# A change to a kernel

A Trainium2 kernel in raw Bass. Each change is traced through the code before it is run; then its result is given, and at the end why.

## The inputs

From the reference program:

~~~python
D_MODEL = 1024
BATCH = 1
SEQ = 256
DEPTH = 2
CTX_LEN = 256
GRID_W = 64
ROPE_BASE = 10000.0
NORM_EPS = 1e-6
LN_EPS = 1e-5
NEG_INF = -1e30
N_MOD = 9
FFN_RES = 0.5
D_FF = 2816
A_HEADS = 8
A_KV_HEADS = 2
A_HEAD_DIM = 64
A_WINDOW = 128
A_BLOCK = 128
B_CH = 512
B_KERNEL = 31
A_Q_W = A_HEADS * A_HEAD_DIM
A_KV_W = A_KV_HEADS * A_HEAD_DIM
AB_IN_W = A_Q_W + 2 * A_KV_W + 2 * B_CH
AB_OUT_W = A_Q_W + B_CH
C_HEADS = 8
C_Q_LORA = 256
C_KV_LORA = 256
C_NOPE = 128
C_ROPE = 64
C_V = 128
C_BLOCK = 128
kernel_name = "hybrid_prefix_dit_macaron_block"
_drawn_inputs = setup_inputs
def setup_inputs(seed: int = 0) -> dict:
    key = jax.random.key(seed)
    ks = jax.random.split(key, 32)
    f32 = jnp.float32
    n_even = (DEPTH + 1) // 2
    n_odd = DEPTH // 2
    def w(k, shape, fan_in, gain=1.0):
        return jax.random.normal(k, shape, f32) * (gain * fan_in ** -0.5)
    def ones_noise(k, shape):
        return 1.0 + 0.02 * jax.random.normal(k, shape, f32)
    def small(k, shape):
        return 0.02 * jax.random.normal(k, shape, f32)
    return {
        "x": jax.random.normal(ks[0], (BATCH, SEQ, D_MODEL), f32),
        "c": jax.random.normal(ks[1], (BATCH, D_MODEL), f32),
        "ctx": jax.random.normal(ks[2], (BATCH, CTX_LEN, D_MODEL), f32),
        "c_ctx": jax.random.normal(ks[3], (D_MODEL,), f32),
        "w_mod": w(ks[4], (DEPTH, D_MODEL, N_MOD * D_MODEL), D_MODEL, 0.5),
        "b_mod": small(ks[5], (DEPTH, N_MOD * D_MODEL)),
        "g_norm": ones_noise(ks[6], (DEPTH, 3, D_MODEL)),
        "ffn_w_in": w(ks[7], (DEPTH, 2, D_MODEL, 2 * D_FF), D_MODEL),
        "ffn_w_out": w(ks[8], (DEPTH, 2, D_FF, D_MODEL), D_FF),
        "ab_w_in": w(ks[9], (n_even, D_MODEL, AB_IN_W), D_MODEL),
        "a_sink": 0.5 * jax.random.normal(ks[10], (n_even, A_HEADS), f32),
        "b_w_dw": w(ks[11], (n_even, B_KERNEL, B_CH), B_KERNEL),
        "b_b_dw": small(ks[12], (n_even, B_CH)),
        "b_ln_g": ones_noise(ks[13], (n_even, B_CH)),
        "b_ln_b": small(ks[14], (n_even, B_CH)),
        "ab_w_out": w(ks[15], (n_even, AB_OUT_W, D_MODEL), AB_OUT_W),
        "c_w_dq": w(ks[16], (n_odd, D_MODEL, C_Q_LORA), D_MODEL),
        "c_g_q": ones_noise(ks[17], (n_odd, C_Q_LORA)),
        "c_w_uq": w(ks[18], (n_odd, C_Q_LORA, C_HEADS * (C_NOPE + C_ROPE)), C_Q_LORA),
        "c_w_dkv": w(ks[19], (n_odd, D_MODEL, C_KV_LORA + C_ROPE), D_MODEL),
        "c_g_kv": ones_noise(ks[20], (n_odd, C_KV_LORA)),
        "c_w_uk": w(ks[21], (n_odd, C_KV_LORA, C_HEADS * C_NOPE), C_KV_LORA),
        "c_w_uv": w(ks[22], (n_odd, C_KV_LORA, C_HEADS * C_V), C_KV_LORA),
        "c_w_o": w(ks[23], (n_odd, C_HEADS * C_V, D_MODEL), C_HEADS * C_V),
        "g_final": ones_noise(ks[24], (D_MODEL,)),
    }
def setup_inputs(seed=0):
    import zlib
    import numpy as np
    out = dict(_drawn_inputs(seed))
    spreads = {}
    factors = {'b_mod': 2.697,
     'g_norm': 8.0,
     'a_sink': 8.0,
     'b_b_dw': 28.725,
     'b_ln_g': 37.213,
     'b_ln_b': 41.964,
     'c_g_q': 8.0,
     'c_g_kv': 22.354,
     'g_final': 23.341}
    for name, (base, spread) in spreads.items():
        noise = np.random.default_rng([zlib.crc32(name.encode()), seed]).standard_normal(out[name].shape)
        drawn = base * np.exp(spread * noise) if base else spread * noise
        out[name] = __import__('jax').numpy.asarray(drawn.astype(out[name].dtype))
    for name, factor in factors.items():
        out[name] = (out[name] * factor).astype(out[name].dtype)
    return out
~~~

## The kernel

This version passes the check below. Parts that the changes do not touch are left out, as marked.

~~~python
from contextlib import ExitStack
import numpy as np
import concourse.bass as bass
from concourse import mybir
P = 128
D = 1024
DT = D // P
LAT, CTX = 256, 256
TOK = LAT + CTX
D_FF = 2816
GROUPS = (8, 8, 6)
SLAB = 2048
HALF = SLAB // 2
HEADS = 8
A_DIM, A_KV, B_CH, TAPS = 64, 2, 512, 31
CT = B_CH // P
PAD = TAPS // 2
NOPE, ROPE, C_V, LORA = 128, 64, 128, 256
N_MOD = 9
MODT = N_MOD * DT
GRID_W = 64
NORM_EPS, LN_EPS = 1e-6, 1e-5
NEG = -1e30
FFN_SLABS = sum(g + 4 for g in GROUPS)
# ... lines 25 to 28 left out
W_MLA = W_FFN2 + FFN_SLABS
# ... lines 30 to 39 left out
MOD_FIRST = 2 * DT
# ... lines 41 to 48 stand in the diff
for _name in NORMS:
    NORM_BASE[_name], CALL[_name] = _n, _c
# ... lines 51 to 60 left out
V_BDW = V_BMOD + 2 * MODT
V_LNG = V_BDW + CT
V_LNB = V_LNG + CT
V_GQ = V_LNB + CT
V_GKV = V_GQ + 2
V_SINK = V_GKV + 2
V_WDW = V_SINK + HEADS
N_VEC = V_WDW + CT * TAPS
C_ID, C_MASK, C_COS, C_SIN = 0, P, 3 * P, 3 * P + LAT
# ... lines 70 to 72 left out
def build(nc, tokens, cond, gain, cond_cols, vecs, consts, wmod, wstream, out):
    F32, F32R, I32 = mybir.dt.float32, mybir.dt.float32r, mybir.dt.int32
    ALU, ACT, AX = mybir.AluOpType, mybir.ActivationFunctionType, mybir.AxisListType
    ds = bass.ds
    with ExitStack() as ctx:
        def sb(name, shape, dt=F32, where=ctx):
            return where.enter_context(nc.sbuf_tensor(name, shape, dt))
        def sem(name):
            return ctx.enter_context(nc.semaphore(name))
        xT = sb("xT", [P, DT, TOK])
        a_hi = sb("a_hi", [P, DT, TOK], F32R)
        a_lo = sb("a_lo", [P, DT, TOK], F32R)
        h_hi = sb("h_hi", [P, 8, TOK], F32R)
        h_lo = sb("h_lo", [P, 8, TOK], F32R)
        raw = sb("raw", [P, 2, SLAB])
        w_hi = sb("w_hi", [P, 2, SLAB], F32R)
        w_lo = sb("w_lo", [P, 2, SLAB], F32R)
        with ExitStack() as wide:
            spare = sb("spare", [P, 2048], where=wide)
        latent_copies = sb("latent_copies", [P, 3, TOK])
        kr_even_hi = sb("kr_even_hi", [P, TOK], F32R)
        work = sb("work", [P, 4, TOK])
        with ExitStack() as norms:
            sq = sb("sq", [P, 2, TOK], where=norms)
            ss = sb("ss", [P, 2, TOK], where=norms)
# ... lines 98 to 103 left out
        ones = sb("ones", [P, P])
# ... lines 105 to 107 left out
        vec = sb("vec", [P, N_VEC])
# ... lines 109 to 114 left out
        scale = sb("scale", [P, 6, 2, DT])
# ... lines 116 to 118 left out
        smax = sb("smax", [P, 32])
        nmax = sb("nmax", [P, 32])
# ... lines 121 to 131 stand in the diff
            y_lo = sb("y_lo", [P, 2, LAT + 2 * PAD], F32R, where=padded)
        gate_rows = sb("gate_rows", [P, D + P])
# ... lines 134 to 143 left out
        q_hi = sb("q_hi", [P, 7, TOK], F32R)
        q_lo = sb("q_lo", [P, 7, TOK], F32R)
        l_hi = sb("l_hi", [P, 3, TOK], F32R)
        l_lo = sb("l_lo", [P, 3, TOK], F32R)
# ... lines 148 to 154 left out
        cos, sin = cst[:, C_COS:C_COS + LAT], cst[:, C_SIN:C_SIN + LAT]
        xn, full = work[:, 0:2], work[:, 2:4]
# ... lines 157 to 164 left out
        tanh_half = work[:, 3]
# ... lines 166 to 172 stand in the diff
        MOD_BANK = (4, 5)
        mod_rows_sb = ss[:, 1]
# ... lines 175 to 179 left out
        hi_ready = sem("hi_ready")
        lo_ready = sem("lo_ready")
        slab_done = sem("slab_done")
# ... lines 183 to 185 left out
        mod_cols = sem("mod_cols")
# ... lines 187 to 196 left out
        colsum = sem("colsum")
        rstd_ready = sem("rstd_ready")
        rstd_bc = sem("rstd_bc")
        xn_ready = sem("xn_ready")
        nhi_ready = sem("nhi_ready")
        normed = sem("normed")
# ... lines 203 to 225 left out
        step_done = sem("step_done")
        turned_done = sem("turned_done")
        rinv_ready = sem("rinv_ready")
# ... lines 229 to 235 stand in the diff
        scores_done = sem("scores_done")
        nmax_ready = sem("nmax_ready")
        exp_done = sem("exp_done")
# ... lines 239 to 250 left out
        stat_sq = sem("stat_sq")
        stat_add = sem("stat_add")
        stat_ready = sem("stat_ready")
        lat_copy = sem("lat_copy")
# ... lines 255 to 273 left out
        def half(v):
            return slice(v * LAT, (v + 1) * LAT)
# ... lines 276 to 287 left out
        def one_part(hi, lo, i):
            return [(slice(0, P), hi[:, i])], [(slice(0, P), hi[:, i], lo[:, i])]
        AB_PIECES = [(0, 4, (slab_done, W_AB + 1), True), (1, 5, (step_done, 1), False)]
        AB_PIECES += [(2 + t, t, (slab_done, W_AB + 2), True) for t in range(2)]
# ... lines 292 to 300 stand in the diff
            if ends is None:
                n_step += 1
# ... lines 303 to 336 stand in the diff
                found.append((h, qts, at))
                at += len(qts)
# ... lines 339 to 348 left out
        AB_UNITS = ab_units()
        MLA_UNITS = units([(h, ((qt, 0),)) for h in range(HEADS) for qt in range(2)])
# ... lines 351 to 447 left out
        def _(pool):
# ... lines 449 to 451 left out
            def split_lo(w, slot):
                pool.wait_ge(hi_ready, w + 1)
                pool.tensor_tensor(w_lo[:, slot], raw[:, slot], w_hi[:, slot].bitcast(F32),
                                   ALU.subtract).then_inc(lo_ready, 1)
# ... lines 456 to 487 left out
            pool.wait_ge(lo_ready, W_MLA + 2)
            pool.memset(kr_even_hi[HIGH].bitcast(F32), 0.0).then_inc(kr_zeros, 1)
# ... lines 490 to 496 stand in the diff
            def split_hi(w, slot, base, i=None):
                value = 16 * (base // 2 + 1)
                act.wait_ge(raw_loaded[slot], value if i is None else i * 16 + value)
                act.activation(w_hi[:, slot], raw[:, slot], ACT.Copy).then_inc(hi_ready, 1)
# ... lines 501 to 503 left out
            def norm_apply(name, tiles, emit):
                base = NORM_BASE[name]
                for k in range(tiles):
                    act.wait_ge(xn_ready, base + k + 1)
                    if k >= 2:
                        act.wait_ge(normed, base + k - 1)
                    emit(k)
# ... lines 511 to 551 left out
            def ffn(s, nt, tail):
                w, f, b = FFN_W[s], s * FFN_STEPS, B_FFN[s]
                for g, size in enumerate(GROUPS):
# ... lines 555 to 569 left out
                    with act.Fori(0, 3, 2) as i:
                        for j in range(2):
                            act.wait_ge(slab_done, i + (w + j + 1))
                            act.wait_ge(raw_loaded[(w + j) % 2], i * 8 + 16 * ((w + j + 2) // 2 + 1))
# ... lines 574 to 595 stand in the diff
                        u = u0 + i
                        act.wait_ge(nmax_ready, u + 1)
# ... lines 598 to 604 stand in the diff
                        if e >= 4:
                            act.wait_ge(pv_done, u0 // 2 + e // 2 - 1)
                        act.activation(pt_unit(pt_hi_buf, e, units[e][1]), pt_bank(e, units[e][1]),
                                       ACT.Copy).then_inc(pt_hi, 1)
                    if i >= 6 and i % 2 == 0:
# ... lines 610 to 617 stand in the diff
            act.wait_ge(gp_const, 2)
            act.activation(cpad[:, :, 0:2], ccol[:], ACT.Silu).then_inc(cond_ready, 1)
            for k in range(DT):
                act.wait_ge(in_tok[k // 2], 16)
                act.activation(first_sq(k), xT[:, k], ACT.Square).then_inc(sq_ready, 1)
# ... lines 623 to 767 left out
            def ln_emit(k):
                for dst in (full[:, k % 2], a_hi[:, 4 + k]):
                    last = act.activation(dst, xn[:, k % 2], ACT.Silu, bias=vec[:, V_LNB + k:V_LNB + k + 1],
                                          scale=vec[:, V_LNG + k:V_LNG + k + 1])
                last.then_inc(nhi_ready, 1)
            norm_apply("ln", CT, ln_emit)
            both_tail("ffn1", W_AB + 9, B_AB)
# ... lines 775 to 810 stand in the diff
                k0 = (lambda x: x) if i is None else (lambda x: x + i * 6)
# ... lines 812 to 853 left out
        def _(dve):
            count = [0]
            def link(ins):
                count[0] += 1
                ins.then_inc(chain, 1)
                dve.wait_ge(chain, count[0])
# ... lines 860 to 870 left out
            def finalize(layer, place, parts=("shift", "scale", "gate")):
                s = 3 * layer + place
                base = layer * MODT + place * 3 * DT
                def summed(dst, c):
                    b = vec[:, V_BMOD + base + c * DT:V_BMOD + base + (c + 1) * DT]
                    return dve.tensor_tensor(dst, modc[:, :, base + c * DT:base + (c + 1) * DT],
                                             b.unsqueeze(1).to_broadcast([P, 2, DT]), ALU.add)
                if "shift" in parts:
                    link(summed(shift[:, s], 0))
                if "scale" in parts:
                    link(summed(mtmp[:], 1))
                    g = vec[:, V_G + s * DT:V_G + (s + 1) * DT].unsqueeze(1).to_broadcast([P, 2, DT])
                    link(dve.scalar_tensor_tensor(out=scale[:, s], in0=mtmp[:], scalar=1.0, in1=g,
                                                  op0=ALU.add, op1=ALU.mult))
                if "gate" in parts:
                    link(summed(mtmp[:], 2))
                    link(dve.tensor_scalar(gate[:, s], mtmp[:], 1.0 if place == 1 else 0.5, None, ALU.mult))
# ... lines 888 to 894 left out
            def rsqrt(call, sums, c0, inv_n, eps):
                dve.wait_ge(colsum, call + 1)
                root(sums, c0, inv_n, eps)
# ... lines 898 to 922 left out
            def norm_apply(name, bank, tiles, nt, src, dst_hi, dst_lo):
                base = NORM_BASE[name]
                dve.wait_ge(rstd_bc, CALL[name] + 1)
                for k in range(tiles + 1):
                    if k < tiles:
                        dve.tensor_tensor(xn[:, k % 2, 0:nt], src(k), ps[bank][:, 0:nt],
                                          ALU.mult).then_inc(xn_ready, 1)
                    if k >= 1:
                        e = k - 1
                        dve.wait_ge(nhi_ready, base + e + 1)
                        dve.tensor_tensor(dst_lo(e), full[:, e % 2, 0:nt], dst_hi(e).bitcast(F32),
                                          ALU.subtract).then_inc(normed, 1)
# ... lines 935 to 1022 left out
            def split_lo(w, slot, i=None):
                dve.wait_ge(hi_ready, w + 1 if i is None else i + (w + 1))
                dve.tensor_tensor(w_lo[:, slot], raw[:, slot], w_hi[:, slot].bitcast(F32),
                                  ALU.subtract).then_inc(lo_ready, 1)
            def ffn(s, nt, tail, n0=0, finals=()):
# ... lines 1028 to 1034 left out
                for g, size in enumerate(GROUPS):
# ... lines 1036 to 1072 left out
                    if phase in mods:
                        n0 += 8
# ... lines 1075 to 1105 stand in the diff
            def dve_taps(first, last):
                for n in range(first, last):
                    c, tap = dve_tap(n)
                    sums, whole = tap_view(ps[LN_BANK][:]), tap_view(conv[:, c])
# ... lines 1110 to 1134 left out
            def ab_low(j):
                bank, tile, _, _ = AB_PIECES[j]
                dve.wait_ge(piece_hi, j + 1)
                dve.tensor_tensor(h_lo[:, tile], ps[bank][:], h_hi[:, tile].bitcast(F32),
                                  ALU.subtract).then_inc(piece_lo, 1)
            def glu(c):
                dve.wait_ge(glu_sig, c + 1)
                dve.wait_ge(slab_done, GLU_SLAB[c] + 1)
# ... lines 1143 to 1156 stand in the diff
                        b = slice(at, at + 1)
                        dve.wait_ge(exp_done, u0 + e + 1)
                        link(dve.reciprocal(rinv[:, b], den[:, b]))
                        if e >= 2:
                            dve.wait_ge(pt_done, u0 + e - 1)
                        dve.tensor_scalar(rdiag[:, e % 2], ident, rinv[:, b], None, ALU.mult).then_inc(rdiag_ready, 1)
                    if 3 <= i < len(units) + 3:
                        e = i - 3
                        qts = units[e][1]
# ... lines 1166 to 1232 left out
            for i in range(len(units) + 5):
# ... lines 1234 to 1304 left out
                if i == LN_UNIT + 5:
# ... lines 1306 to 1308 left out
                    dve.tensor_tensor(ss[:, 0], ss[:, 0], ss[:, 1], ALU.add).then_inc(stat_add, 1)
                if i == LN_UNIT + 6:
                    rsqrt(CALL["ln"], ps[LN_BANK][:, 0:4], 0, 1.0 / B_CH, LN_EPS)
            norm_apply("ln", LN_BANK, CT, TOK, lambda k: conv[:, k], lambda k: a_hi[:, 4 + k], lambda k: a_lo[:, 4 + k])
# ... lines 1313 to 1338 stand in the diff
            def last_low(r, i=None):
                dve.wait_ge(hi_ready, W_FFN3 + r + 1 if i is None else i * 6 + (W_FFN3 + r + 1))
                at = last_place(r)
                dve.tensor_tensor(low_slabs[at], raws[at], high_slabs[at].bitcast(F32), ALU.subtract).then_inc(lo_ready, 1)
# ... lines 1343 to 1393 left out
        def _(pe):
            def passes(dst, lhs_hi, lhs_lo, rhs_hi, rhs_lo, start, stop):
                pe.matmul(dst, lhs_lo, rhs_hi, start=start, stop=False, skip_group_check=True)
                pe.matmul(dst, lhs_hi, rhs_lo, start=False, stop=False, skip_group_check=True)
                return pe.matmul(dst, lhs_hi, rhs_hi, start=False, stop=stop, skip_group_check=True)
            def weights(slot, c0, n=P):
                return w_hi[:, slot, c0:c0 + n], w_lo[:, slot, c0:c0 + n]
# ... lines 1401 to 1450 left out
            def token_colsum(bank, sums, nt):
                for c in range(nt // P):
                    last = pe.matmul(ps[bank][:, c:c + 1], sums[:, c * P:(c + 1) * P], ones[:, 0:1],
                                     start=True, stop=True)
                last.then_inc(colsum, 1)
# ... lines 1456 to 1458 left out
            def token_spread(call, bank, c0, n):
                pe.wait_ge(rstd_ready, call + 1)
                for c in range(n):
                    last = pe.matmul(ps[bank][:, c * P:(c + 1) * P], ry[:, c0 + c:c0 + c + 1].to_broadcast([P, P]), ident,
                                     start=True, stop=True)
                last.then_inc(rstd_bc, 1)
# ... lines 1465 to 1528 left out
            def ffn(s, name, nt, tail):
                w, f, b = FFN_W[s], s * FFN_STEPS, B_FFN[s]
                for g, size in enumerate(GROUPS):
# ... lines 1532 to 1534 left out
                    with pe.Fori(0 if g else 2, size - 1, 2) as i:
                        for j in range(2):
# ... lines 1537 to 1548 left out
                            for t in range(2):
                                bank = ps[2 * p + t][:, 0:nt]
                                for k in range(DT):
                                    _, lo = weights(slot, t * HALF + k * P)
                                    last = pe.matmul(bank, lo, a_hi[:, k, 0:nt], start=False, stop=k == DT - 1,
                                                     skip_group_check=True)
# ... lines 1555 to 1562 left out
                    with pe.Fori(0, 3, 2) as i:
                        for j in range(2):
                            out_slab(b, (w + j) % 2, j, size, hidden_tile, nt, w, i, hidden if j == 0 else None)
# ... lines 1566 to 1584 stand in the diff
                            m = 4 * n + k
# ... lines 1586 to 1598 left out
                    if 2 <= i < len(units) + 2:
                        e = i - 2
# ... lines 1601 to 1606 stand in the diff
# ... lines 1607 to 1849 left out
            ffn(1, "ffn1", TOK, ffn_tail("ffn2"))
# ... lines 1851 to 1914 stand in the diff
# ... lines 1915 to 1918 left out
                return [(lo, a_hi[:, h]), (hi, a_lo[:, h]), (hi, a_hi[:, h]), (both, k_both), (both, k_hi[:])]
# ... lines 1920 to 1926 stand in the diff
# ... lines 1927 to 1997 left out
    slabs, at = [], 0
    for size in GROUPS:
        slabs.append(gate_up[:, at:at + size].transpose(1, 2, 0, 3).reshape(size, P, SLAB))
        part = w_out[:, :, at:at + size].reshape(4, 2, P, size * P).transpose(0, 2, 1, 3).reshape(4, P, 2 * size * P)
# ... lines 2002 to 2008 left out
    ins = _tiles(w_in, DT, P).reshape(2, n, P, HALF).transpose(1, 2, 0, 3).reshape(n, P, SLAB)
# ... lines 2010 to 2024 left out
    half, glu = aq // 2, 2 * P
# ... lines 2026 to 2029 left out
    ab = [_pairs(wab, DT), taps[:1], _pairs(wq[:, half:], DT), taps[1:], _pairs(ab_w_out, DT)]
# ... lines 2031 to 2033 left out
    kr = np.concatenate([c_w_dkv[:, LORA:], c_w_dkv[:, LORA:]], axis=1)
    kr = _tiles(kr, DT, P).reshape(P, HALF)
    mla = [_pairs(c_w_dq, DT), _pairs(c_w_dkv[:, :LORA], DT),
           np.concatenate([kr, uq[:, :HALF]], axis=1)[None], uq[:, HALF:][None],
           _tiles(c_w_uk, 2, P).transpose(1, 0, 2, 3).reshape(1, P, SLAB),
           c_w_uv.reshape(2, P, D).transpose(1, 0, 2).reshape(1, P, SLAB),
           _pairs(c_w_o, DT)]
# ... lines 2041 to 2051 left out
    half = ROPE // 2
# ... lines 2053 to 2056 left out
    sign = np.tile(np.concatenate([-np.ones(half // 2), np.ones(half // 2)]), 2)
    cos, sin = np.cos(ang).T, (np.sin(ang) * sign).T
# ... lines 2059 to 2096 left out
~~~

## The check

Each version is built for the chip and then run in the instruction-level simulator with its race detector on. The run must end, and the outputs must be finite and agree with the reference within bounds. A version can fail by a data race, a semaphore race, a deadlock, NaN or inf, wrong values, a read of memory that it has not written, or a refusal by the build. The simulator fills memory that was never written with NaN and refuses most reads of bytes that still belong to an earlier tile. The race detector takes semaphore waits and drains, with what follows from them, as order. Queue order serves between TensorE's matmuls and transposes, except in the row-tile case below; on another engine it does not order a compute instruction's write after an earlier compute instruction's read, whatever the distance. It also counts as data races, when nothing orders them, two engines on one PSUM bank and 32-partition quadrant, reads included; two matmuls from different row tiles of one tiling mode into one bank and quadrant; and two Pool instructions in which different Q7 cores both read or both write the same 16 partitions, the cores being counted from each operand's start partition. A wait on an engine's compute instruction covers its earlier compute instructions. Most reads of SBUF or PSUM bytes last written under another tensor's name are refused, padding included.

## Change 1, to the kernel above

~~~diff
--- before.py
+++ after.py
@@ -41,8 +41,8 @@
 WARM = 12
 MOD_STEPS = FFN_SLABS - 4
 MOD_PHASES = ((0, 1, 2, 3, 4), (0, 1, 2, 3, 4), (1,), ())
-NORMS = ("ffn0", "ab", "ln", "ffn1", "ffn2", "mla", "cq", "ckv", "ffn3", "final")
-NORM_TILES = {"ffn0": 2 * DT, "ab": 2 * DT, "ln": 4, "ffn1": 2 * DT, "ffn2": 2 * DT, "mla": 2 * DT, "cq": 2, "ckv": 2}
+NORMS = ("ffn0", "ab", "ln", "ffn1", "ffn2", "mla", "ckv", "ffn3", "final")
+NORM_TILES = {"ffn0": 2 * DT, "ab": 2 * DT, "ln": 4, "ffn1": 2 * DT, "ffn2": 2 * DT, "mla": 2 * DT, "ckv": 2}
 SPLIT = ("ab", "ffn1", "ffn2", "mla")
 NORM_BASE, CALL = {}, {}
 _n = _c = 0
@@ -121,11 +121,12 @@
         den = sb("den", [P, 32])
         masses = sb("masses", [P, 32, 2])
         rinv = sb("rinv", [P, 32])
-        rv = sb("rv", [P, 4])
-        ri = sb("ri", [P, 4], I32)
-        ry = sb("ry", [P, 4])
-        hv = sb("hv", [P, 4])
-        rt = sb("rt", [P, 4])
+        rv = sb("rv", [P, 6])
+        ri = sb("ri", [P, 6], I32)
+        q_scale = sb("q_scale", [P, 2, 2])
+        ry = sb("ry", [P, 6])
+        hv = sb("hv", [P, 6])
+        rt = sb("rt", [P, 6])
         squares = sb("squares", [P, 4])
         with ExitStack() as padded:
             y_hi = sb("y_hi", [P, 2, LAT + 2 * PAD], F32R, where=padded)
@@ -166,7 +167,8 @@
         MLA_PT = [(l_hi[:, 0:2], pt_hi1[:]), (l_lo[:, 0:2], pt_lo1[:])]
         ps = [ctx.enter_context(nc.psum_tensor(f"ps{i}", [P, 512], F32)) for i in range(8)]
         OUTB = 4
-        S_BANK, PT_BANK, O_BANK, NORM_BANK = (1, 4, 5), (6, 7), (0, 3), 6
+        S_BANK, PT_BANK, O_BANK, NORM_BANK = (4, 5, 1), (6, 7), (0, 3), 6
+        KV_BANK = 7
         AB_S_BANK, AB_O_BANK, LN_BANK = (0, 1), 2, 3
         GLU_BANKS = ((4, 5), (6, 7), (4, 5), (4, 5))
         HALF_BANK = (2, 4)
@@ -229,7 +231,7 @@
         spread_done = sem("spread_done")
         spread_copy = sem("spread_copy")
         o_scaled = sem("o_scaled")
-        rope_ctx = sem("rope_ctx")
+        cq_lo = sem("cq_lo")
         rope_full = sem("rope_full")
         piece_hi = sem("piece_hi")
         piece_lo = sem("piece_lo")
@@ -292,9 +294,10 @@
         AB_PIECES += [(4, 2, (step_done, 2), True), (4, 3, (slab_done, Q23 + 1), True)]
         N_AB = len(AB_PIECES)
         AB_TURN = (1, None, 2, 3, 4, 5)
-        MLA_STEPS = [[("kr", 0)], [("q", 0), ("q", 1)], [("q", 2), ("q", 3)], [("q", 4), ("q", 5)]]
-        MLA_STEPS += [[("kn", 2 * i), ("kn", 2 * i + 1)] for i in range(4)]
-        MLA_STEPS += [[("v", 2 * i), ("v", 2 * i + 1)] for i in range(4)]
+        MLA_STEPS = [(("kr", 0),), (("q", 0), ("q", 1)), (("q", 2), ("q", 3)), (("q", 4), ("q", 5))]
+        MLA_STEPS += [(("kn", 2 * i), ("kn", 2 * i + 1)) for i in range(4)]
+        MLA_STEPS += [(("v", 2 * i), ("v", 2 * i + 1)) for i in range(4)]
+        MLA_BANKS = ((6,), (0, 1), (4, 5), (0, 1), (4, 5), (2, 3), (6, 7), (4, 5), (2, 3), (0, 1), (6, 7), (2, 3))
         MLA_SIGNAL, n_step = [], 2
         for i in range(len(MLA_STEPS)):
             ends = {1: W_MLA + 3, 3: W_MLA + 4, 7: W_MLA + 5, 11: W_MLA + 6}.get(i)
@@ -303,34 +306,25 @@
                 MLA_SIGNAL.append((step_done, n_step))
             else:
                 MLA_SIGNAL.append((slab_done, ends))
-        MLA_PIECES, MLA_PIECES_BY = [], []
+        MLA_ORDER = [("q", n) for n in range(4)] + [("kr", 0), ("q", 4)] + [("kn", n) for n in range(4)]
+        MLA_ORDER += [("q", 5)] + [("kn", n) for n in range(4, 8)] + [("v", n) for n in range(8)]
+        MLA_PIECES = {}
         for i, parts in enumerate(MLA_STEPS):
             for t, (kind, n) in enumerate(parts):
-                bank = ps[2 * (i % 3) + t]
+                bank = ps[MLA_BANKS[i][t]]
                 if kind == "kr":
                     his = [(LOW, kr_even_hi[LOW]), (HIGH, kr_odd_hi[HIGH]), (LOW, kr_odd[LOW]), (HIGH, kr_even[HIGH])]
                     los = [(LOW, kr_even_hi[LOW], kr_even[LOW]), (HIGH, kr_odd_hi[HIGH], kr_odd[HIGH])]
-                    piece = (bank, his, los, ((0, LAT),), MLA_SIGNAL[i])
                 elif kind == "q" and n >= 4:
                     even, odd = q_hi[:, n], q_lo[:, n]
                     his = [(LOW, even[LOW]), (HIGH, odd[HIGH])]
                     los = [(LOW, even[LOW], even[HIGH]), (HIGH, odd[HIGH], odd[LOW])]
-                    piece = (bank, his, los, ((0, LAT), (LAT, TOK)), MLA_SIGNAL[i])
-                elif kind == "q":
-                    piece = (bank, *one_part(q_hi, q_lo, n), (), MLA_SIGNAL[i])
-                elif kind == "kn":
-                    piece = (bank, *one_part(a_hi, a_lo, n), (), MLA_SIGNAL[i])
                 else:
-                    piece = (bank, *one_part(h_hi, h_lo, n), (), MLA_SIGNAL[i])
-                MLA_PIECES.append(piece)
-            MLA_PIECES_BY.append(N_AB + len(MLA_PIECES))
-        ROPE_INDEX = {}
-        CTX_INDEX = {}
-        for j, p in enumerate(MLA_PIECES, N_AB):
-            if p[3]:
-                ROPE_INDEX[j] = len(ROPE_INDEX)
-                if len(p[3]) == 1:
-                    CTX_INDEX[j] = len(CTX_INDEX)
+                    his, los = one_part(*{"q": (q_hi, q_lo), "kn": (a_hi, a_lo), "v": (h_hi, h_lo)}[kind], n)
+                MLA_PIECES[kind, n] = (bank, his, los, MLA_SIGNAL[i])
+        TURNED = (("kr", 0), ("q", 4), ("q", 5))
+        def mla_evicted(kind, n):
+            return N_AB + MLA_ORDER.index((kind, n)) + 1
         def units(order):
             found, at = [], 0
             for h, qts in order:
@@ -490,7 +484,8 @@
             pool.wait_ge(kr_zeros, 1)
             pool.memset(kr_odd_hi[LOW].bitcast(F32), 0.0).then_inc(kr_zeros, 1)
             pool.wait_ge(kr_zeros, 2)
-            for w in range(W_MLA + 2, W_MLA + 8):
+            pool.wait_ge(lo_ready, W_MLA + 4)
+            for w in range(W_MLA + 4, W_MLA + 8):
                 split_lo(w, w % 2)
         @block.scalar
         def _(act):
@@ -574,22 +569,16 @@
                             act.activation(w_hi[:, (w + j) % 2], raw[:, (w + j) % 2],
                                            ACT.Copy).then_inc(hi_ready, 1)
                     w, b = w + 4, b + 4
-            def pieces(j, piece, base_wait=None):
-                src, his, _, runs, (s, value) = piece
-                act.wait_ge(s, value)
-                whole = src[:]
-                if runs:
-                    r = ROPE_INDEX[j]
-                    if len(runs) == 1:
-                        if j >= 2:
-                            act.wait_ge(piece_lo, j - 1)
-                        act.activation(full[:, r % 2, LAT:TOK], src[:, LAT:TOK], ACT.Copy).then_inc(rope_ctx, 1)
-                    act.wait_ge(rope_full, r + 1)
-                    whole = full[:, r % 2]
+            def piece_high(kind, n):
+                src, his, _, (s, value) = MLA_PIECES[kind, n]
+                if (kind, n) in TURNED:
+                    act.wait_ge(rope_full, TURNED.index((kind, n)) + 1)
+                else:
+                    act.wait_ge(s, value)
                 for rows, hi in his:
-                    last = act.activation(hi, whole[rows], ACT.Copy)
+                    last = act.activation(hi, src[rows], ACT.Copy)
                 last.then_inc(piece_hi, 1)
-            def attention(units, u0, factor, pt_hi_buf, out_to):
+            def attention(units, u0, pt_hi_buf, out_to, last_values):
                 for i in range(len(units) + 5):
                     if i < len(units):
                         h, qts, at = units[i]
@@ -598,7 +587,10 @@
                         if i >= 3:
                             act.wait_ge(pt_done, u - 2)
                         act.activation(probs[:, i % 3], ps[S_BANK[i % 3]][:], ACT.Exp, bias=nmax[:, at:at + 1],
-                                       scale=factor, accum_out=den[:, at:at + 1]).then_inc(exp_done, 1)
+                                       scale=q_scale[:, 0, qts[0][0]:qts[0][0] + 1],
+                                       accum_out=den[:, at:at + 1]).then_inc(exp_done, 1)
+                    if i == 0:
+                        last_values()
                     if 2 <= i < len(units) + 2:
                         e = i - 2
                         act.wait_ge(pt_done, u0 + e + 1)
@@ -610,8 +602,8 @@
                         p = (i - 6) // 2
                         act.wait_ge(pv_done, u0 // 2 + p + 1)
                         act.activation(out_to(a_hi, p), ps[O_BANK[p % 2]][:, 0:LAT], ACT.Copy).then_inc(ot_hi, 1)
-                    if i in (2, 5):
-                        n = i // 3
+                    if i in (5, 8):
+                        n = i // 3 - 1
                         act.wait_ge(gate_spread, n + 1)
                         act.activation(gate_row[:, n * 512:(n + 1) * 512], ps[2][:], ACT.Copy).then_inc(gate_copy, 1)
             act.wait_ge(in_cond, 16)
@@ -775,36 +767,45 @@
             ffn(1, TOK, lambda w, b: both_tail("ffn2", w, b))
             ffn(2, TOK, lambda w, b: both_tail("mla", w, b))
             w = W_MLA
-            for i, nt in ((0, LAT), (1, TOK)):
-                act.wait_ge(slab_done, w + i + 1)
-                for t in range(2):
-                    dst = latent_copies[:, 0, t * LAT:(t + 1) * LAT] if i == 0 else latent_copies[:, 1 + t]
-                    act.activation(dst, ps[2 * i + t][:, 0:nt], ACT.Copy).then_inc(lat_copy, 1)
-                    if i:
-                        act.wait_ge(stat_ready, 1)
-                    act.activation(sq[:, t, 0:nt], ps[2 * i + t][:, 0:nt], ACT.Square).then_inc(stat_sq, 1)
-                split_hi(w + i + 2, (w + i) % 2, w + i + 2)
-            def lora_emit(g, nt, dst):
-                def emit(k):
-                    gcol = vec[:, g + k:g + k + 1]
-                    act.activation(full[:, k % 2, 0:nt], xn[:, k % 2, 0:nt], ACT.Copy, scale=gcol)
-                    act.activation(dst(k), xn[:, k % 2, 0:nt], ACT.Copy, scale=gcol).then_inc(nhi_ready, 1)
-                return emit
-            norm_apply("cq", 2, lora_emit(V_GQ, LAT, lambda k: l_hi[:, 0, k * LAT:(k + 1) * LAT]))
-            def step_pieces(first, last):
-                for i in range(first, last):
-                    for j in range(MLA_PIECES_BY[i - 1] if i else N_AB, MLA_PIECES_BY[i]):
-                        pieces(j, MLA_PIECES[j - N_AB])
-                    if MLA_SIGNAL[i][0] is slab_done:
-                        x = MLA_SIGNAL[i][1] - 1
-                        split_hi(x + 2, x % 2, x + 2)
-            act.wait_ge(normed, NORM_BASE["cq"] + 2)
-            step_pieces(0, 2)
-            act.wait_ge(piece_lo, MLA_PIECES_BY[0])
-            norm_apply("ckv", 2, lora_emit(V_GKV, TOK, lambda k: l_hi[:, 1 + k]))
-            act.wait_ge(normed, NORM_BASE["ckv"] + 2)
-            step_pieces(2, len(MLA_STEPS))
-            attention(MLA_UNITS, len(AB_UNITS), (NOPE + ROPE) ** -0.5, MLA_PT[0], mla_out)
+            act.wait_ge(slab_done, w + 1)
+            split_hi(w + 2, w % 2, w + 2)
+            for t in range(2):
+                act.activation(l_hi[:, 0, half(t)], ps[t][:, 0:LAT], ACT.Copy,
+                               scale=vec[:, V_GQ + t:V_GQ + t + 1])
+                act.activation(sq[:, t, 0:LAT], ps[t][:, 0:LAT], ACT.Square).then_inc(stat_sq, 1)
+            act.wait_ge(slab_done, w + 2)
+            for t in range(2):
+                act.activation(work[:, t], ps[2 + t][:], ACT.Square).then_inc(stat_sq, 1)
+            split_hi(w + 3, (w + 1) % 2, w + 3)
+            for t in range(2):
+                act.activation(latent_copies[:, 1 + t], ps[2 + t][:], ACT.Copy,
+                               scale=vec[:, V_GKV + t:V_GKV + t + 1]).then_inc(lat_copy, 1)
+            piece_high("q", 0)
+            piece_high("q", 1)
+            for k in range(2):
+                act.wait_ge(xn_ready, NORM_BASE["ckv"] + k + 1)
+                act.activation(l_hi[:, 1 + k], ps[2 + k][:], ACT.Copy).then_inc(nhi_ready, 1)
+            split_hi(w + 4, w % 2, w + 4)
+            piece_high("q", 2)
+            piece_high("q", 3)
+            piece_high("kr", 0)
+            act.wait_ge(slab_done, w + 4)
+            split_hi(w + 5, (w + 1) % 2, w + 5)
+            piece_high("q", 4)
+            for n in range(4):
+                piece_high("kn", n)
+            piece_high("q", 5)
+            for n in range(4, 8):
+                piece_high("kn", n)
+            act.wait_ge(slab_done, w + 5)
+            split_hi(w + 6, w % 2, w + 6)
+            for n in range(6):
+                piece_high("v", n)
+            def last_values():
+                for n in (6, 7):
+                    piece_high("v", n)
+                split_hi(w + 7, (w + 1) % 2, w + 7)
+            attention(MLA_UNITS, len(AB_UNITS), MLA_PT[0], mla_out, last_values)
             lat_tail("ffn3", W_MLA + 6, B_MLA)
             f0 = 3 * FFN_STEPS
             def last_high(r, i=None):
@@ -1075,31 +1076,23 @@
                     phase += 1
                     w, b = w + 4, b + 4
                 return n0
-            def rotate(src, dst):
-                sw, t1, t2 = sq[:, 0, 0:LAT], sq[:, 0, LAT:TOK], sq[:, 1, 0:LAT]
-                dve.stream_shuffle(sw, src, [(i + 16) % 32 for i in range(32)])
-                link(dve.tensor_tensor(t1, src, cos, ALU.mult))
-                link(dve.tensor_tensor(t2, sw, sin, ALU.mult))
-                return dve.tensor_tensor(dst, t1, t2, ALU.add)
-            def pieces(j, piece):
-                src, _, los, runs, (s, value) = piece
+            def rotate(kind, n):
+                src, _, _, (s, value) = MLA_PIECES[kind, n]
                 dve.wait_ge(s, value)
-                if runs:
-                    r = ROPE_INDEX[j]
-                    if len(runs) == 1:
-                        dve.wait_ge(rope_ctx, CTX_INDEX[j] + 1)
-                    for n, (c0, c1) in enumerate(runs):
-                        ins = rotate(src[:, c0:c1], full[:, r % 2, c0:c1])
-                        if n == len(runs) - 1:
-                            ins.then_inc(rope_full, 1)
-                        else:
-                            link(ins)
-                    whole = full[:, r % 2]
+                if kind == "kr":
+                    src, t1, c, sn = src[:, 0:LAT], sq[:, 0, 0:LAT], cos, sin
                 else:
-                    whole = src[:]
-                dve.wait_ge(piece_hi, j + 1)
+                    src, t1 = tap_view(src[:]), tap_view(sq[:, 5 - n])
+                    c, sn = (x.unsqueeze(1).to_broadcast([P, 2, LAT]) for x in (cos, sin))
+                link(dve.tensor_tensor(t1, src, c, ALU.mult))
+                link(dve.stream_shuffle(src, src, [(i + 16) % 32 for i in range(32)]))
+                link(dve.tensor_tensor(src, src, sn, ALU.mult))
+                dve.tensor_tensor(src, src, t1, ALU.add).then_inc(rope_full, 1)
+            def piece_low(kind, n):
+                src, _, los, _ = MLA_PIECES[kind, n]
+                dve.wait_ge(piece_hi, mla_evicted(kind, n))
                 for rows, hi, lo in los:
-                    last = dve.tensor_tensor(lo, whole[rows], hi.bitcast(F32), ALU.subtract)
+                    last = dve.tensor_tensor(lo, src[rows], hi.bitcast(F32), ALU.subtract)
                 last.then_inc(piece_lo, 1)
             def tap_view(x):
                 return x.rearrange("p (v n) -> p v n", v=2)
@@ -1143,14 +1136,18 @@
                 dve.scalar_tensor_tensor(out=ypad[:, c, :, PAD:PAD + LAT], in0=tap_view(tanh_half), scalar=1.0,
                                          in1=tap_view(ps[GLU_BANKS[c][0]][:]), op0=ALU.add,
                                          op1=ALU.mult).then_inc(glu_done, 1)
-            def attention(units, u0, factor, pt_hi_buf, pt_lo_buf, out_to):
+            def attention(units, u0, pt_hi_buf, pt_lo_buf, out_to):
                 for i in range(len(units) + 6):
                     if i < len(units):
                         h, qts, at = units[i]
                         b = slice(at, at + 1)
                         dve.wait_ge(scores_done, u0 + i + 1)
                         link(dve.tensor_reduce(smax[:, b], ps[S_BANK[i % 3]][:], AX.X, ALU.max))
-                        dve.tensor_scalar(nmax[:, b], smax[:, b], -factor, None, ALU.mult).then_inc(nmax_ready, 1)
+                        dve.tensor_scalar(nmax[:, b], smax[:, b], q_scale[:, 1, qts[0][0]:qts[0][0] + 1], None,
+                                          ALU.mult).then_inc(nmax_ready, 1)
+                    if i == 0:
+                        for n in (6, 7):
+                            piece_low("v", n)
                     if 1 <= i < len(units) + 1:
                         e = i - 1
                         at = units[e][2]
@@ -1313,26 +1310,48 @@
             dve.wait_ge(lo_ready, W_AB + 11)
             both_tail(1, "ffn1", W_AB + 9, B_AB)
             n0 = ffn(1, TOK, lambda s, w, b: both_tail(s, "ffn2", w, b), n0, ((), (1, 0), (1, 1)))
-            n0 = ffn(2, TOK, lambda s, w, b: both_tail(s, "mla", w, b), n0)
+            n0 = ffn(2, TOK, lambda s, w, b: both_tail(s, "mla", w, b), n0, ((), (1, 2)))
             assert n0 == 2 * MODT
-            dve.wait_ge(mod_cols, 2 * MODT)
-            finalize(1, 2)
-            for i, nt in ((0, LAT), (1, TOK)):
-                dve.wait_ge(stat_sq, CT + 2 * i + 2)
-                dve.tensor_tensor(ss[:, i, 0:nt], sq[:, 0, 0:nt], sq[:, 1, 0:nt], ALU.add).then_inc(stat_ready, 1)
-            rsqrt(CALL["cq"], ps[NORM_BANK][:, 0:2], 0, 1.0 / LORA, NORM_EPS)
-            dve.wait_ge(lat_copy, 2)
-            norm_apply("cq", NORM_BANK, 2, LAT, lambda k: latent_copies[:, 0, k * LAT:(k + 1) * LAT],
-                       lambda k: l_hi[:, 0, k * LAT:(k + 1) * LAT], lambda k: l_lo[:, 0, k * LAT:(k + 1) * LAT])
-            rsqrt(CALL["ckv"], ps[NORM_BANK + 1][:, 0:4], 0, 1.0 / LORA, NORM_EPS)
-            for j in range(N_AB, MLA_PIECES_BY[1]):
-                pieces(j, MLA_PIECES[j - N_AB])
-            dve.wait_ge(lat_copy, 4)
-            norm_apply("ckv", NORM_BANK + 1, 2, TOK, lambda k: latent_copies[:, 1 + k],
-                       lambda k: l_hi[:, 1 + k], lambda k: l_lo[:, 1 + k])
-            for j in range(MLA_PIECES_BY[1], MLA_PIECES_BY[-1]):
-                pieces(j, MLA_PIECES[j - N_AB])
-            attention(MLA_UNITS, len(AB_UNITS), (NOPE + ROPE) ** -0.5, *MLA_PT, mla_out)
+            w = W_MLA
+            split_lo(w + 2, w % 2)
+            for t in range(2):
+                dve.wait_ge(stat_sq, CT + t + 1)
+                dve.scalar_tensor_tensor(out=l_lo[:, 0, half(t)], in0=ps[t][:, 0:LAT],
+                                         scalar=vec[:, V_GQ + t:V_GQ + t + 1], in1=l_hi[:, 0, half(t)].bitcast(F32),
+                                         op0=ALU.mult, op1=ALU.subtract).then_inc(cq_lo, 1)
+            dve.tensor_tensor(ss[:, 0, 0:LAT], sq[:, 0, 0:LAT], sq[:, 1, 0:LAT], ALU.add).then_inc(stat_ready, 1)
+            dve.wait_ge(stat_sq, CT + 4)
+            dve.tensor_tensor(ss[:, 1], work[:, 0], work[:, 1], ALU.add).then_inc(stat_ready, 1)
+            split_lo(w + 3, (w + 1) % 2)
+            rsqrt(CALL["ckv"], ps[KV_BANK][:, 0:6], 0, 1.0 / LORA, NORM_EPS)
+            rotate("kr", 0)
+            dve.wait_ge(rstd_bc, CALL["ckv"] + 1)
+            for k in range(2):
+                dve.wait_ge(lat_copy, k + 1)
+                dve.tensor_tensor(ps[2 + k][:], latent_copies[:, 1 + k], ps[KV_BANK][:], ALU.mult).then_inc(xn_ready, 1)
+            piece_low("q", 0)
+            piece_low("q", 1)
+            for k in range(2):
+                dve.wait_ge(nhi_ready, NORM_BASE["ckv"] + k + 1)
+                dve.tensor_tensor(l_lo[:, 1 + k], ps[2 + k][:], l_hi[:, 1 + k].bitcast(F32),
+                                  ALU.subtract).then_inc(normed, 1)
+            piece_low("q", 2)
+            piece_low("q", 3)
+            factor = (NOPE + ROPE) ** -0.5
+            for sign in range(2):
+                link(dve.tensor_scalar(q_scale[:, sign], ry[:, 4:6], -factor if sign else factor, None, ALU.mult))
+            rotate("q", 4)
+            piece_low("kr", 0)
+            piece_low("q", 4)
+            for n in range(4):
+                piece_low("kn", n)
+            rotate("q", 5)
+            piece_low("q", 5)
+            for n in range(4, 8):
+                piece_low("kn", n)
+            for n in range(6):
+                piece_low("v", n)
+            attention(MLA_UNITS, len(AB_UNITS), *MLA_PT, mla_out)
             dve.wait_ge(lo_ready, W_MLA + 8)
             lat_tail(4, "ffn3", W_MLA + 6, B_MLA)
             f0 = 3 * FFN_STEPS
@@ -1566,19 +1585,25 @@
                     w, b = w + 4, b + 4
             def ffn_tail(name):
                 return lambda w, b, size, inputs: both_tail(name, b, w, size, hidden_tile, inputs)
-            def attention(units, u0, chunks, v, pt_buf):
+            def attention(units, u0, chunks, v, pt_buf, last_values):
                 for i in range(len(units) + 5):
                     if i < len(units):
                         h, qts, _ = units[i]
                         if i >= 3:
                             pe.wait_ge(exp_done, u0 + i - 2)
+                        else:
+                            pe.wait_ge(piece_lo, mla_evicted(*(("kn", 7), ("kn", 7), ("v", 3))[i]))
                         parts = chunks(h, qts[0][0])
                         for n, (lhs, rhs) in enumerate(parts):
                             last = pe.matmul(ps[S_BANK[i % 3]][:], lhs, rhs, start=n == 0, stop=n == len(parts) - 1,
                                              skip_group_check=True)
                         last.then_inc(scores_done, 1)
-                    if i in (1, 4):
-                        n = i // 3
+                    if i == 0:
+                        last_values()
+                    if i == 3:
+                        pe.wait_ge(piece_lo, mla_evicted("v", 7))
+                    if i in (4, 7):
+                        n = i // 3 - 1
                         if n:
                             pe.wait_ge(gate_copy, n)
                         for k in range(4):
@@ -1601,6 +1626,8 @@
                         pe.wait_ge(rdiag_ready, e + 1)
                         if e >= 2:
                             pe.wait_ge(pt_lo, u0 + e - 1)
+                        else:
+                            pe.wait_ge(piece_lo, mla_evicted("v", 4 + e))
                         for k in range(TOK // P):
                             last = pe.matmul(ps[PT_BANK[e % 2]][:, k * P:(k + 1) * P],
                                              probs[:, e % 3, k * P:(k + 1) * P], rdiag[:, e % 2],
@@ -1851,64 +1878,81 @@
             ffn(2, "ffn2", TOK, ffn_tail("mla"))
             w = W_MLA
             head("mla", w)
-            pe.wait_ge(stat_ready, 1)
-            token_colsum(NORM_BANK, ss[:, 0], LAT)
+            slot = (w + 2) % 2
+            key_bank = ps[MLA_BANKS[0][0]]
+            pe.wait_ge(hi_ready, w + 3)
+            for k in range(DT):
+                for part in (a_hi, a_lo):
+                    pe.matmul(key_bank[:], w_hi[:, slot, k * P:(k + 1) * P], part[:, k],
+                              start=k == 0 and part is a_hi, stop=False, skip_group_check=True)
+            for n, (c0, tiles) in enumerate(((4, 2), (0, 4))):
+                pe.wait_ge(stat_ready, n + 1)
+                for c in range(tiles):
+                    last = pe.matmul(ps[KV_BANK][:, c0 + c:c0 + c + 1], ss[:, n, c * P:(c + 1) * P], ones[:, 0:1],
+                                     start=True, stop=True)
+            last.then_inc(colsum, 1)
             pe.wait_ge(lo_ready, w + 3)
-            pe.wait_ge(lat_copy, 2)
-            slot = (w + 2) % 2
             for k in range(DT):
-                last = passes(ps[0][:], *weights(slot, k * P), a_hi[:, k], a_lo[:, k], k == 0, k == DT - 1)
-            last.then_inc(step_done, 1)
-            token_spread(CALL["cq"], NORM_BANK, 0, 2)
-            pe.wait_ge(stat_ready, 2)
-            token_colsum(NORM_BANK + 1, ss[:, 1], TOK)
-            pe.wait_ge(normed, NORM_BASE["cq"] + 2)
-            pe.wait_ge(lat_copy, 4)
+                last = pe.matmul(key_bank[:], w_lo[:, slot, k * P:(k + 1) * P], a_hi[:, k],
+                                 start=False, stop=k == DT - 1, skip_group_check=True)
+            last.then_inc(MLA_SIGNAL[0][0], 1)
             def queries(i, slot, c0):
                 for t in range(4):
                     for k in range(2):
                         c = k * LAT
-                        last = passes(ps[2 * (i % 3) + t // 2][:, (t % 2) * LAT:(t % 2 + 1) * LAT],
+                        last = passes(ps[MLA_BANKS[i][t // 2]][:, (t % 2) * LAT:(t % 2 + 1) * LAT],
                                       *weights(slot, c0 + (2 * t + k) * P), l_hi[:, 0, c:c + LAT],
                                       l_lo[:, 0, c:c + LAT], k == 0, k == 1)
-                return last
-            def step(i, emit):
-                if i >= 3:
-                    pe.wait_ge(piece_lo, MLA_PIECES_BY[i - 3])
-                emit().then_inc(MLA_SIGNAL[i][0], 1)
-            step(1, lambda: queries(1, slot, HALF))
-            token_spread(CALL["ckv"], NORM_BANK + 1, 0, 4)
+                last.then_inc(MLA_SIGNAL[i][0], 1)
+            pe.wait_ge(cq_lo, 2)
+            queries(1, slot, HALF)
+            token_spread(CALL["ckv"], KV_BANK, 0, 4)
             pe.wait_ge(lo_ready, w + 4)
-            step(2, lambda: queries(2, (w + 3) % 2, 0))
-            step(3, lambda: queries(3, (w + 3) % 2, HALF))
+            queries(2, (w + 3) % 2, 0)
+            pe.wait_ge(piece_lo, mla_evicted("q", 1))
+            queries(3, (w + 3) % 2, HALF)
+            def nope_keys(i, parts):
+                for t in range(2):
+                    m = 2 * (i - 4) + t
+                    for part in parts:
+                        for k in range(2):
+                            lhs, rhs = (w_lo if part == 2 else w_hi), (l_lo if part == 1 else l_hi)
+                            c0 = (2 * m + k) * P
+                            last = pe.matmul(ps[MLA_BANKS[i][t]][:], lhs[:, (w + 4) % 2, c0:c0 + P], rhs[:, 1 + k],
+                                             start=part == 0 and k == 0, stop=part == 2 and k == 1, skip_group_check=True)
+                if 2 in parts:
+                    last.then_inc(MLA_SIGNAL[i][0], 1)
+            def values(i):
+                kt = i - 8
+                for t in range(2):
+                    for k in range(2):
+                        last = passes(ps[MLA_BANKS[i][t]][:], l_hi[:, 1 + k, kt * P:(kt + 1) * P],
+                                      l_lo[:, 1 + k, kt * P:(kt + 1) * P],
+                                      *weights((w + 5) % 2, k * D + t * 512, 512), k == 0, k == 1)
+                last.then_inc(MLA_SIGNAL[i][0], 1)
             pe.wait_ge(normed, NORM_BASE["ckv"] + 2)
+            pe.wait_ge(hi_ready, w + 5)
+            pe.wait_ge(piece_lo, mla_evicted("q", 3))
+            nope_keys(4, (0, 1))
+            nope_keys(5, (0, 1))
             pe.wait_ge(lo_ready, w + 5)
-            def nope_keys(i):
-                def emit():
-                    for t in range(2):
-                        m = 2 * (i - 4) + t
-                        for k in range(2):
-                            last = passes(ps[2 * (i % 3) + t][:], *weights((w + 4) % 2, (2 * m + k) * P),
-                                          l_hi[:, 1 + k], l_lo[:, 1 + k], k == 0, k == 1)
-                    return last
-                return emit
-            def values(i):
-                def emit():
-                    kt = i - 8
-                    for t in range(2):
-                        for k in range(2):
-                            last = passes(ps[2 * (i % 3) + t][:], l_hi[:, 1 + k, kt * P:(kt + 1) * P],
-                                          l_lo[:, 1 + k, kt * P:(kt + 1) * P],
-                                          *weights((w + 5) % 2, k * D + t * 512, 512), k == 0, k == 1)
-                    return last
-                return emit
-            for i in range(4, 8):
-                step(i, nope_keys(i))
+            nope_keys(4, (2,))
+            nope_keys(5, (2,))
+            pe.wait_ge(piece_lo, mla_evicted("kr", 0))
+            nope_keys(6, (0, 1, 2))
+            pe.wait_ge(piece_lo, mla_evicted("kn", 1))
+            nope_keys(7, (0, 1, 2))
             pe.wait_ge(lo_ready, w + 6)
-            for i in range(8, 12):
-                step(i, values(i))
-            pe.wait_ge(piece_lo, N_AB + len(MLA_PIECES))
+            pe.wait_ge(piece_lo, mla_evicted("kn", 3))
+            values(8)
+            pe.wait_ge(piece_lo, mla_evicted("q", 5))
+            values(9)
+            pe.wait_ge(piece_lo, mla_evicted("kn", 5))
+            values(10)
             pe.wait_ge(kr_zeros, 2)
+            def last_values():
+                pe.wait_ge(piece_lo, mla_evicted("v", 1))
+                values(11)
             def mla_chunks(h, qt):
                 n, c = h // 2, (h % 2) * LAT + qt * P
                 hi, lo = q_hi[:, n, c:c + P], q_lo[:, n, c:c + P]
@@ -1920,7 +1964,7 @@
             def mla_v(h, kt):
                 n, c = 2 * kt + h // 4, (h % 4) * C_V
                 return h_hi[:, n, c:c + C_V], h_lo[:, n, c:c + C_V]
-            attention(MLA_UNITS, len(AB_UNITS), mla_chunks, mla_v, MLA_PT)
+            attention(MLA_UNITS, len(AB_UNITS), mla_chunks, mla_v, MLA_PT, last_values)
             for j in range(4):
                 out_slab(B_MLA, (W_MLA + 6 + j) % 2, j, DT, lambda k, c: (a_hi[:, k, c], a_lo[:, k, c]), LAT, W_MLA + 6, None,
                          (lambda k: pe.wait_ge(ot_lo, AB_PAIRS + k + 1)) if j == 0 else None)
~~~

### Trace

1. The hunks, in order.
 - NORMS loses "cq", so the `NORM_BASE`/`CALL` numbers after it shift.
 - `rv`, `ri`, `ry`, `hv`, `rt` grow from 4 to 6 columns, and `q_scale` [P,2,2] is new.
 - `S_BANK` becomes (4,5,1), and `KV_BANK` = 7 is new.
 - Semaphore `cq_lo` replaces `rope_ctx`.
 - `MLA_BANKS`, `MLA_ORDER`, `MLA_PIECES`, `TURNED` and `mla_evicted` replace the rotation over banks 0..5.
 - Pool drops the low splits of slabs W_MLA+2 and +3; DVE takes them.
 - ACT: `piece_high`, attention scaled by `q_scale`, and a new MLA sequence.
 - DVE: in-place `rotate`, `piece_low`, a new sequence, and `finalize(1, 2)` moved into ffn 2.
 - PE: the matching sequence, per-bank waits, and the last value step inside attention.

2. Counters. The new ckv code makes two increments each of `xn_ready`, `nhi_ready` and `normed`, and one each of `colsum`, `rstd_ready` (through `rsqrt`) and `rstd_bc`. `NORM_TILES` has ckv 2, and it is one call. Bases and calls agree. `stat_sq` rises CT+1..CT+4 and DVE waits on CT+1, +2 and +4. `lat_copy` now rises to 2, and its waits are 1 and 2.

3. Piece order. `MLA_ORDER` is q0-3, kr, q4, kn0-3, q5, kn4-7, v0-7. ACT emits `piece_high` in that order, and DVE `piece_low` likewise, v6 and v7 inside attention at i=0. So `mla_evicted` names the right value: q0 is N_AB+1, kr N_AB+5, v7 N_AB+23.

4. `MLA_SIGNAL`: step 0 gives step_done 3, step 1 slab_done W_MLA+3, step 2 step_done 4, step 3 slab W_MLA+4, steps 4-6 step_done 5,6,7, step 7 slab +5, steps 8-10 step_done 8,9,10, step 11 slab +6. PE increments in that order; steps 4 and 5 finish with parts `(2,)` in order.

5. Could low splits from two engines disorder `lo_ready`? DVE does w+2 and w+3. Pool first runs `pool.wait_ge(lo_ready, W_MLA + 4)`. The old handoff wait at W_MLA+2 indicates that the increments just before it were DVE's own; the lines producing them are left out. Pool starts only after DVE's last, so this is ordered.

6. Slot reuse. Slab w+2 overwrites `w_hi` after slab_done w+1; w+3 after w+2; w+4 after q0's wait on slab_done w+3; w+5 after w+4; w+6 after w+5; w+7 after v6's wait on w+6. Each `w_lo` write follows `hi_ready`, hence the same wait. Closed.

7. The cq latents. ACT copies ps[t] to `l_hi`, then squares it and increments `stat_sq`. DVE waits on CT+t+1 before reading ps[t], so ACT is already on the other bank. The wait on the square covers the copy. PE writes banks 0,1 in `queries(1)` only after `cq_lo` 2, which follows both engines' reads. Closed.

8. ACT writes `work[:, t]`, which held `scaled` tiles in the mla norm. Its own earlier reads of those tiles led through `nhi_ready`, `normed`, PE and slab_done w+2, so the write is ordered.

9. Statistics. PE puts cq sums in bank 7 columns 4,5 and ckv sums in 0..3, and signals once. `rsqrt` reads 0:6, and all six columns are written. `token_spread` overwrites bank 7 after `rstd_ready`, which follows that read. Columns 4:6 of `ry` feed `q_scale`; the `rstd_bc` wait orders that read after the write of `ry`.

10. Scaling algebra. cq without its rstd passes linearly through W_uq and the rotation, so a score row lacks rstd of its query, which is the partition. Exp takes factor·rstd and `nmax` takes −factor·rstd; rstd is positive, so the maximum is preserved. The sums come from raw squares, before the gain. ckv keeps a real normalisation: raw·gain times the spread. Values agree.

11. `rotate`. kr: t1 = `sq[:, 0, 0:LAT]`, which DVE itself read for `ss`. Is that write after read open? `stat_ready` goes to PE colsum, and DVE's `colsum` wait precedes it. q4 uses `sq[:, 1]`, covered by the same path. q5 uses `sq[:, 0]`, last read by kr's add; that add's `rope_full` leads to ACT's `piece_hi`, awaited in `piece_low("kr", 0)`. Closed.

12. Operands of `rotate`: each `tensor_tensor` has one PSUM input and one SBUF input, within the PSUM page's limit of one tensor input from PSUM for VectorE. Outputs are fp32. The shuffle is in place on PSUM, same address in and out per element, after t1 is linked; for q4/q5 its view is three-dimensional with 512 contiguous floats. The Trainium skill does not say this is refused. A small doubt stays.

13. ckv. DVE writes ps[2+k] after `lat_copy` k+1, when ACT has finished that bank. ACT reads it after `xn_ready`, DVE reads again after `nhi_ready`. PE puts kn2,3 there after `normed` base+2. Closed.

14. Banks by step. q2,q3 take 4,5, idle since the norm. q4,q5 on 0,1 wait for q1. kn0,1 on 4,5 wait for q3. kn4,5 on 6,7 wait for kr; bank 7's spread was read by DVE before that. kn6,7 on 4,5 wait for kn1; v0,1 on 2,3 for kn3; v2,3 on 0,1 for q5; v4,5 on 6,7 for kn5; v6,7 on 2,3 for v1. No step enters a bank early.

15. Attention. Unit 0 on bank 4 and unit 1 on bank 5 wait for kn7; unit 2 on bank 1 waits for v3; transposes on 6 and 7 wait for v4 and v5. At i=3 PE waits for v7, before the gate spread into bank 2 at i=4; the placement of the first output product on bank 0 is left out, but it needs transposed probabilities first issued at i=2 and then evicted. ACT copies gates at 5 and 8, PE spreads at 4 and 7: n = 0, 1 on both.

16. `MLA_PT` lies in `l_hi[:, 0:2]`, while `values(11)` reads `l_hi[:, 1]`. Could the first eviction overwrite it? PE issues `values(11)` at i=0 and the transpose at i=2; matmuls complete in order per the TensorE page, and ACT waits on `pt_done`. Closed; the low half follows likewise.

17. Deadlock walk. PE i=0 scores, then waits for v1, already done by both others. ACT does v0-5, waits `nmax_ready`, exps, then v6, v7. DVE does v0-5, unit 0's maximum, then waits for v6. PE's `values(11)` needs neither. Earlier: ACT waits `xn_ready` after q1; DVE gives it before `piece_low("q", 0)`. PE's rstd wait precedes only work DVE does later. No cycle.

18. `finalize(1, 2)` now rides at index 1 of ffn 2, whose only mod phase is 1; ffn 1 passes finals in the same shape. Its wait is in left-out lines, and nothing printed contradicts it. The SBUF tensors grow by 56 bytes per partition in all, summed over their own sizes.

19. Forecast: no fault found. The riskiest new access is the P^T write into `l_hi` still read by the last value step, closed by `act.wait_ge(pt_done, u0 + e + 1)`. Residual doubt lies with the in-place shuffle and the hidden finalize wait. A pass is expected.

Verdict before the run: it passes the check (chance of passing: 80 in 100).

### Result

The version passed the check. It also gave the right result on a Trainium2 chip.

## Why change 1 passed

A near version failed with a data race:

~~~text
PsumBankConflict: PSUM bank conflict (core 0): DVE READ(ps0) and the earlier Activation READ(ps0) both use PSUM bank 0, partitions 0-31, and nothing orders them: the earlier instruction is Activation instruction #570 and engine DVE is only synchronized with Activation instructions through #568.
Prior Instruction I-1961 : ACT Activation out=[dt.float32@sq_set:[[1024, 128], [1, 256]]] in=[dt.float32@ps0_set:[[512, 128], [1, 256]], 0, 1, 0] func=ActivationFunctionType.Square  update:S[stat_sq]++1
[cut]
~~~

From that version to this one:

~~~diff
--- before.py
+++ after.py
@@ -232,5 +232,4 @@
         spread_copy = sem("spread_copy")
         o_scaled = sem("o_scaled")
-        cq_hi = sem("cq_hi")
         cq_lo = sem("cq_lo")
         rope_full = sem("rope_full")
@@ -773,6 +772,5 @@
             for t in range(2):
                 act.activation(l_hi[:, 0, half(t)], ps[t][:, 0:LAT], ACT.Copy,
-                               scale=vec[:, V_GQ + t:V_GQ + t + 1]).then_inc(cq_hi, 1)
-            for t in range(2):
+                               scale=vec[:, V_GQ + t:V_GQ + t + 1])
                 act.activation(sq[:, t, 0:LAT], ps[t][:, 0:LAT], ACT.Square).then_inc(stat_sq, 1)
             act.wait_ge(slab_done, w + 2)
@@ -1318,9 +1316,8 @@
             split_lo(w + 2, w % 2)
             for t in range(2):
-                dve.wait_ge(cq_hi, t + 1)
+                dve.wait_ge(stat_sq, CT + t + 1)
                 dve.scalar_tensor_tensor(out=l_lo[:, 0, half(t)], in0=ps[t][:, 0:LAT],
                                          scalar=vec[:, V_GQ + t:V_GQ + t + 1], in1=l_hi[:, 0, half(t)].bitcast(F32),
                                          op0=ALU.mult, op1=ALU.subtract).then_inc(cq_lo, 1)
-            dve.wait_ge(stat_sq, CT + 2)
             dve.tensor_tensor(ss[:, 0, 0:LAT], sq[:, 0, 0:LAT], sq[:, 1, 0:LAT], ALU.add).then_inc(stat_ready, 1)
             dve.wait_ge(stat_sq, CT + 4)
~~~

The place most easily broken is the new cq path, where ACT and DVE both read banks 0 and 1. ACT's Copy and Square each read `ps[t]`, and DVE's `scalar_tensor_tensor` reads it too. In this version both ACT reads of a bank come first, and the Square increments `stat_sq`. DVE takes `dve.wait_ge(stat_sq, CT + t + 1)` before it reads. A wait on that Square covers the earlier Copy, so ACT has left bank t when DVE enters it.

The near version issued both Copies first, each incrementing `cq_hi`, and then both Squares. DVE waited only for `cq_hi` t+1. The message fits: DVE was synchronized through Activation #568, likely the Copy of `ps[0]`, while #570, the Square of `ps0`, was unordered. The DVE READ(ps0) is likely the `scalar_tensor_tensor` at t = 0. Its later `dve.wait_ge(stat_sq, CT + 2)` came too late.

The rule that decides the near version is that two engines may not be on one PSUM bank and quadrant at once, reads included. It comes from the message, and the Trainium skill's PSUM page says the same, with reads measured. `queries(1, slot, HALF)` refills banks 0 and 1 only after `pe.wait_ge(cq_lo, 2)`. The near version on a chip: not run.

The trace in hindsight. The forecast was right. Step 7 decided it: it names the Square's increment, the wait at CT+t+1 and ACT's move to the other bank. The near version had the increment, but not that wait before DVE's read. Step 19 ranked the P^T write as riskiest instead, which step 16 also closes.

One step is false. Step 17 says v1 is "already done by both others" when PE waits for it. Before that PE has waited only for kn7, N_AB+15, and v1 is N_AB+17, so PE may truly block there. There is still no cycle, since ACT and DVE evict v0 and v1 without needing step 11.

Steps 5, 14, 15 and 18 leaned partly on left-out lines. The pass settles step 12's doubt about the in-place shuffle and step 18's about `finalize(1, 2)`.

To carry over. When a change makes two engines read the same PSUM bank, check that the second engine's wait covers the first engine's last access to that bank, not only the instruction that made its data.
